# A change to a kernel

A Trainium2 kernel in raw Bass for eight cores. Each change is traced through the code before it is run; then its result is given, and at the end why.

## The inputs

From the reference program:

~~~python
D_MODEL = 1024
BATCH = 4
SEQ = 4096
DEPTH = 1
GRID_W = 64
HEAD_DIM = 64
N_NA_HEADS = D_MODEL // 128
NA_WIDTH = N_NA_HEADS * HEAD_DIM
WIN_H = 8
WIN_W = 16
N_FOURIER_GROUPS = 4
FOURIER_WIDTH = D_MODEL // 2
FOURIER_GROUP_DIM = FOURIER_WIDTH // N_FOURIER_GROUPS
IN_WIDTH = 3 * NA_WIDTH + FOURIER_WIDTH + 2 * D_MODEL
D_FF = 4 * D_MODEL
N_MOD = 6
EPS = 1e-6
def setup_inputs(seed: int = 0) -> dict:
    key = jax.random.key(seed)
    ks = jax.random.split(key, 18)
    f32 = jnp.float32
    def nrm(k, shape, fan_in):
        return jax.random.normal(k, shape, f32) * (fan_in ** -0.5)
    L = DEPTH
    return {
        "x": jax.random.normal(ks[0], (BATCH, SEQ, D_MODEL), f32),
        "c": jax.random.normal(ks[1], (BATCH, D_MODEL), f32),
        "norm1_w": 1.0 + 0.05 * jax.random.normal(ks[2], (L, D_MODEL), f32),
        "norm2_w": 1.0 + 0.05 * jax.random.normal(ks[3], (L, D_MODEL), f32),
        "w_ada": nrm(ks[4], (L, D_MODEL, N_MOD * D_MODEL), D_MODEL) * 0.5,
        "b_ada": 0.02 * jax.random.normal(ks[5], (L, N_MOD * D_MODEL), f32),
        "w_in": nrm(ks[6], (L, D_MODEL, IN_WIDTH), D_MODEL),
        "b_in": 0.02 * jax.random.normal(ks[7], (L, IN_WIDTH), f32),
        "q_norm_w": 1.0 + 0.05 * jax.random.normal(ks[8], (L, HEAD_DIM), f32),
        "k_norm_w": 1.0 + 0.05 * jax.random.normal(ks[9], (L, HEAD_DIM), f32),
        "rpb": 0.1 * jax.random.normal(ks[10], (L, N_NA_HEADS, 2 * WIN_H - 1, 2 * WIN_W - 1), f32),
        "w_na_out": nrm(ks[11], (L, NA_WIDTH, D_MODEL), NA_WIDTH),
        "w_fn_out": nrm(ks[12], (L, FOURIER_WIDTH, D_MODEL), FOURIER_WIDTH),
        "b_fn_out": 0.02 * jax.random.normal(ks[13], (L, D_MODEL), f32),
        "w_o": nrm(ks[14], (L, D_MODEL, D_MODEL), D_MODEL),
        "w_mlp_in": nrm(ks[15], (L, D_MODEL, D_FF), D_MODEL),
        "w_mlp_out": nrm(ks[16], (L, D_FF, D_MODEL), D_FF),
    }
~~~

## The kernel

This version passes the check below. Parts that the changes do not touch are left out, as marked.

~~~python
import contextlib
import numpy as np
import ml_dtypes
import concourse.bass as bass
import concourse.mybir as mybir
from concourse.bass_utils import run_bass_kernel_spmd
F32 = mybir.dt.float32
BF16 = mybir.dt.bfloat16
AF = mybir.ActivationFunctionType
ALU = mybir.AluOpType
AX = mybir.AxisListType
EPS = 1e-6
KB = 1024
ARENA_BYTES = 206 * KB
NEG = -30000.0
# ... lines 16 to 21 stand in the diff
    last = ["q0", "k0", "v0", "q1", "k1", "v1", "q2", "k2", "m0", "q3", "k3", "v2", "K0", "K1", "V0", "K2", "K3", "m1",
            "V1", "v3"]
    groups = [["q0", "q1", "q2", "k0", "q3", "k1", "v0", "k2", "v1", "k3", "v2", "v3"],
              [kind + str(idx) for kind, idx in fold], [kind + str(idx) for kind, idx in qkv], last]
    order = [(g, name) for g, names in enumerate(groups) for name in names]
    base = [[g for g, _ in order].index(i) for i in range(4)]
    inject = {}
    def put(i, *what):
        inject.setdefault(i, []).append(what)
    for g, pairs in enumerate([((0, 2), (4, 3)), ((0, 4), (9, 5)), ((0, 6), (4, 7)), ((0, 8), (7, 9), (13, 10))]):
# ... lines 32 to 44 left out
    for p in range(len(order) + LAG):
        steps += inject.get(p, [])
        if p < len(order):
# ... lines 48 to 50 left out
            steps.append(("P", p, kind, idx, o, j if kind in "qk" else -1, o not in seen))
            seen.add(o)
# ... lines 53 to 55 left out
        if p - LAG in pend:
            steps.append(("Q", pend.pop(p - LAG)))
    return steps
def filler():
    fill = [[] for _ in range(129)]
    fill[0].append(("T", 0, 0))
    fill[1].append(("T", 0, 1))
    for M in range(8):
        b = 2 + 11 * M
        if M < 6:
            fill[b + 1].append(("S", 22 + 2 * M))
            fill[b + 4].append(("S", 23 + 2 * M))
            fill[b + 6].append(("L", 11 + M))
            fill[b + 7].append(("D", 11 + M))
        for t, h, at in ((0, 0, 1), (0, 1, 3), (1, 0, 7), (1, 1, 9)):
            fill[b + at].append(("V", M, t, h, 0))
            fill[b + at + 1].append(("V", M, t, h, 1))
        for t, e, at in ((0, 0, 6), (0, 1, 7), (1, 0, 11), (1, 1, 12)):
            fill[b + at].insert(0, ("X", M, t, e))
        if M < 7:
# ... lines 76 to 86 stand in the diff
    def din(name, shape, dt=F32):
        return nc.dram_tensor(name, list(shape), dt, kind="ExternalInput").ap()
    x_d = din("x", [4096, 1024])
    smalls_d = din("smalls", [128, 115])
    cst_d = din("cst", [128, 896], BF16)
    wada_d = din("w_ada", [1024, 6144])
    bada_d = din("b_ada", [1, 6144])
# ... lines 94 to 100 stand in the diff
    wo_d = din("w_o", [1024, 1024])
    w1_d = din("w1", [1024, 4096])
# ... lines 103 to 108 stand in the diff
    wna_v = wna_d.rearrange("(a p) n -> p a n", p=128)
    wfna_v = wfna_d.rearrange("(a p) n -> p a n", p=128)
    wfnb_v = wfnb_d.rearrange("(a p) n -> p a n", p=128)
    wo_v = wo_d.rearrange("(kc p) n -> p kc n", p=128)
# ... lines 113 to 118 left out
    QK = [s for s in PROJ if s[5] >= 0]
    NQ = len(QK)
    KJ = [s[5] for s in QK if s[2] == "k"]
    NK = len(KJ)
    EVP = {s[1]: n + 1 for n, s in enumerate(s for s in PROJ if s[5] < 0)}
# ... lines 124 to 129 left out
    BEG, END, EVA, EVD = {}, {}, {}, {}
    def use_ends(key, by_act):
        END[key] = len(END) + 1
# ... lines 133 to 136 left out
    for it in range(129):
# ... lines 138 to 151 left out
    with es:
        arena = es.enter_context(nc.sbuf_tensor("arena", [128, ARENA_BYTES // 2], BF16))
        PS_all = es.enter_context(nc.psum_tensor("ps_all", [128, 4096], F32))
        def sem(name):
            return es.enter_context(nc.semaphore(name))
        def V(off, shape, dt):
            n = int(np.prod(shape[1:]))
            esz = 2 if dt == BF16 else 4
            off = int(off)
            assert off % 4 == 0 and off + n * esz <= ARENA_BYTES, (off, shape)
            v = arena[0:shape[0], off // 2:(off + n * esz) // 2]
            if dt == F32:
                v = v.bitcast(F32)
            if len(shape) == 3:
                v = v.rearrange("p (a b) -> p a b", a=shape[1])
            elif len(shape) == 4:
                v = v.rearrange("p (a b c) -> p a b c", a=shape[1], b=shape[2])
            return v
        def bank(k):
            return PS_all[:, k * 512:(k + 1) * 512]
        def pair(k):
            return PS_all[:, k * 1024:(k + 1) * 1024]
# ... lines 174 to 179 left out
        frow = [[cst[:, 384 + (2 * h + e) * 128:512 + (2 * h + e) * 128] for e in range(2)] for h in range(2)]
        smalls = V(1792, [128, 115], F32)
        c_sb, n1w, n2w, bada_pp = smalls[:, 0:8], smalls[:, 8:16], smalls[:, 16:24], smalls[:, 24:72]
        bin_pp, bfn_pp, qkw, svec = smalls[:, 72:104], smalls[:, 104:112], smalls[:, 112:114], smalls[:, 114:115]
# ... lines 184 to 195 left out
        brow = V(3 * KB, [128, 512], BF16)
# ... lines 197 to 200 left out
        hT_own = V(14 * KB, [128, 8, 2048], BF16)
        qT = V(46 * KB, [128, 4, 2048], BF16)
        kT = V(62 * KB, [128, 4, 2304], BF16)
# ... lines 204 to 219 left out
        att = [V(202 * KB + i * KB, [128, 8, 64], BF16) for i in range(2)]
        rec = [V(204 * KB + i * 32, [128, 8], F32) for i in range(2)]
        Ops = [bank(4)[:, 0:260].rearrange("p (a b) -> p a b", a=4),
               bank(5)[:, 0:260].rearrange("p (a b) -> p a b", a=4)]
# ... lines 224 to 238 stand in the diff
        t1 = [V((70 + i * 2) * KB, [128, 512], F32) for i in range(2)]
        t2 = [V((74 + i * 2) * KB, [128, 512], F32) for i in range(2)]
        stgo = [V((155 + i * 4) * KB, [128, 1024], F32) for i in range(2)]
        Wo = V(187 * KB, [128, 8, 1024], BF16)
# ... lines 243 to 252 left out
        s_cst, s_sm, s_gbc = sem("cst_in"), sem("smalls_in"), sem("gbc_in")
        s_wa, s_sc, s_rep = [sem(f"wada_in{i}") for i in range(4)], sem("silu"), sem("silu_rep")
        s_mod, s_m1, s_vk, s_ak = sem("mod1_mm"), sem("mod1_ready"), sem("dve_own"), sem("act_own")
        s_win = {k: sem(f"w{k}_in") for k in "qrkvw"}
        s_ss, s_lnx = sem("x_ss"), sem("x_ln")
        s_x, s_rst, s_xs = [sem(f"x_in{i}") for i in range(3)], sem("x_rstd"), sem("xs_ready")
# ... lines 259 to 270 stand in the diff
        s_xs2, s_tp2, s_h2 = sem("xs2_ready"), sem("tp2_done"), sem("h2T_ready")
        s_w1 = [sem("w1_in0"), sem("w1_in1")]
        s_st2, s_w2 = [sem("w2_in0"), sem("w2_in1")], sem("w2_ready")
        s_u, s_sqf, s_a, s_d, s_ac2, s_out = sem("up_mm"), sem("up_sq"), sem("up_act"), sem("down_mm"), sem("acc_add"), sem("out_done")
# ... lines 275 to 282 left out
        def spare(key):
            return bank(6 + BEG[key] % 2)
        def zcols(k1):
            return Zv[:, k1:k1 + 1] if k1 in (0, 32) else Zv[:, k1:65 - k1:64 - 2 * k1]
        def pe_program(e):
# ... lines 288 to 297 left out
            def transposes(q, half):
                b = 2 * q + half
                tp = bank_bf(b if b < 4 else 0)
                e.wait_ge(s_xs, 2 * q + 2)
# ... lines 302 to 322 left out
            for s in STEPS:
# ... lines 324 to 326 left out
                elif s[0] == "P":
# ... lines 328 to 330 left out
                    if p >= 6:
                        old = PROJ[p - 6]
                        if old[5] >= 0:
                            e.wait_ge(s_qk, old[5] + 1)
# ... lines 335 to 340 left out
                    out = bank(1 + p % 6)
                    hts = hT_own[:, :, o * 512:(o + 1) * 512] if o < 4 else hTh
                    n = 512 if o < 4 else 256
                    if kind in "qk":
                        for kc in range(8):
                            ins = e.matmul(out[:, 0:n], lhsT=Wqkv["qk".index(kind)][:, kc, idx * 128:(idx + 1) * 128],
# ... lines 347 to 359 left out
                    else:
                        e.wait_ge(s_wa2, 16 * (idx + 1))
                        ins = mod2(out, idx)
                    ins.then_inc(s_pj)
                elif s[0] == "Q":
                    j = s[1]
                    n = 512 if QK[j][4] < 4 else 256
                    e.wait_ge(s_sq, j + 1)
                    if j >= 1:
                        e.wait_ge(s_ln, j)
                    e.matmul(bank(7)[:, 0:n], lhsT=bones, rhs=sq[j % 3][:, 0:n], start=True,
# ... lines 371 to 383 stand in the diff
                e.wait_ge(s_fin, 2 * lp + 2)
                spare_free(e, key)
                tpa = spare(key).bitcast(BF16)
                attf = att[lp % 2].rearrange("p a b -> p (a b)")
                for hp in range(4):
                    ins = e.transpose(out=tpa[:, hp * 128:(hp + 1) * 128], in_=attf[:, hp * 128:(hp + 1) * 128],
                                      identity=ident)
                ins.then_inc(s_mu)
            def fill(f):
                if f[0] == "T":
                    _, M, half = f
                    e.wait_ge(s_xs, 2 * (9 + M) + 2)
# ... lines 396 to 402 left out
                    ins.then_inc(s_mu)
                elif f[0] == "V":
# ... lines 405 to 410 left out
                    for kc in range(4 * part, 4 * part + 4):
                        lhsT = hTs[M % 2][:, kc, t * 128:(t + 1) * 128] if h == 1 else hT_own[:, kc, 2 * M + t::16]
                        ins = e.matmul(spare(key), lhsT=lhsT, rhs=Wup[:, kc, :], start=(kc == 0), stop=(kc == 7))
                    if part == 1:
                        ins.then_inc(s_mu)
                elif f[0] == "X":
# ... lines 417 to 419 left out
                    e.matmul(spare(f), lhsT=frow[0][x], rhs=Vb[2 * t], start=True, stop=False)
                    e.matmul(spare(f), lhsT=frow[1][x], rhs=Vb[2 * t + 1], start=False, stop=True).then_inc(s_mu)
                elif f[0] == "m":
                    e.wait_ge(s_wa2, 16 * (f[1] + 1))
                    spare_free(e, f)
# ... lines 425 to 450 stand in the diff
                e.wait_ge(s_P, it + 1)
                if h % 4 == 0 and lp >= 1:
                    e.wait_ge(s_fin, 2 * (lp - 1) + h // 4 + 1)
                c1, nt = max(lp + 2, 3), 4 if lp < 2 else 5
                for jj in range(nt):
                    ins = e.matmul(Ops[h // 4][:, h % 4, :], lhsT=Pb[it % 4][:, jj * 128:(jj + 1) * 128],
                                   rhs=Vaug[:, c1 - jj, h, :], start=(jj == 0), stop=(jj == nt - 1))
                ins.then_inc(s_PV)
                if h == 3 and lp > 0:
                    att_tp(lp - 1)
            att_tp(15)
# ... lines 462 to 468 stand in the diff
            for it in range(32):
                oc, tb = it // 4, it % 4
# ... lines 471 to 482 stand in the diff
                             stop=(hp == 3))
                for gq in range(4):
                    ins = e.matmul(bank(kb + 3), lhsT=Wfn[:, gq, oA], rhs=YT[:, gq, cols], start=(gq == 0),
                                   stop=(gq == 3))
# ... lines 487 to 502 left out
            for g in range(16):
                if g >= 2:
                    e.wait_ge(s_acc, g - 1)
                for half in range(2):
                    hc = slice(half * 512, (half + 1) * 512)
                    for oc in range(8):
                        ins = e.matmul(pair(g % 2)[:, hc], lhsT=mT[:, oc, g * 128:(g + 1) * 128], rhs=Wo[:, oc, hc],
                                       start=(oc == 0), stop=(oc == 7))
# ... lines 511 to 514 left out
            def up(i):
# ... lines 516 to 518 left out
                for fc in range(8):
# ... lines 520 to 522 left out
                    for kc in range(8):
                        ins = e.matmul(bank(n % 4), lhsT=W1q[qt % 2][:, kc, fc * 128:(fc + 1) * 128],
# ... lines 525 to 548 left out
        def act_program(e):
# ... lines 550 to 553 left out
            def rnorm(q):
                st = stat[:, 2 * q:2 * q + 2]
                e.wait_ge(s_ss, 2 * q + 2)
                e.activation(out=st, in_=st, func=AF.Ln, scale=1.0, bias=eps1k).then_inc(s_lnx)
                e.wait_ge(s_lnx, q + 1)
                e.activation(out=st, in_=st, func=AF.Exp, scale=-0.5).then_inc(s_rst)
# ... lines 560 to 568 left out
            for s in STEPS:
# ... lines 570 to 574 left out
                elif s[0] == "P" and s[5] >= 0:
# ... lines 576 to 581 left out
                    e.activation(out=sq[j % 3][:, 0:n], in_=bank(1 + p % 6)[:, 0:n], func=AF.Square,
                                 bias=bin_pp[:, bcol:bcol + 1], scale=1.0).then_inc(s_sq)
                elif s[0] == "Q":
# ... lines 585 to 588 left out
                    if j >= 2:
                        e.wait_ge(s_qk, j - 1)
                    e.activation(out=rs, in_=bank(7)[:, 0:n], func=AF.Ln, scale=1.0, bias=eps64).then_inc(s_ln)
                    e.wait_ge(s_ln, j + 1)
                    e.activation(out=rs, in_=rs, func=AF.Exp, scale=-0.5).then_inc(s_rs)
                elif s[0] == "E":
                    h = s[1]
                    e.wait_ge(s_bt[h], 16)
# ... lines 597 to 603 stand in the diff
            def fill(f):
                if f[0] == "S":
                    e.wait_ge(s_ss, f[1])
                    square(f[1])
                elif f[0] == "L":
                    rnorm(f[1])
                elif f[0] == "V" and f[4] == 1:
                    _, M, t, h, _ = f
                    e.wait_ge(s_mu, END[f[:4]])
                    if M >= 1:
                        e.wait_ge(s_mu, END[("X", M - 1, t, 1)])
                    e.activation(out=Vb[2 * t + h], in_=spare(f[:4]), func=AF.Copy).then_inc(s_mA)
                elif f[0] == "X" and f[3] == 1:
                    _, M, t, _ = f
                    e.wait_ge(s_mu, END[f])
                    if M >= 1:
                        e.wait_ge(s_x1w[t], 32 * M)
                    e.activation(out=X1b[t][:, 1, :], in_=spare(f), func=AF.Copy).then_inc(s_mA)
                elif f[0] == "Z":
                    k1 = f[1]
                    w = 1 if k1 in (0, 32) else 2
                    zin = spare(f).rearrange("p (b s g l) -> p b s g l", b=2, s=2, l=8)
                    e.wait_ge(s_mu, END[f])
                    if k1 == 0:
                        e.wait_ge(s_PV, 96)
                    e.activation(out=zcols(k1)[64:128], in_=zin[64:128, 1, 0:w], func=AF.Copy).then_inc(s_zB)
            e.wait_ge(s_qk, NQ)
            exp(0)
            exp(1)
            for it in range(128):
                if it + 2 < 128:
                    exp(it + 2)
                for f in FILL[it]:
                    fill(f)
            for f in FILL[128]:
                fill(f)
            for it in range(32):
                oc, kb, st = it // 4, 4 * (it % 2), it % 2
# ... lines 642 to 644 left out
                e.activation(out=sa[st], in_=bank(kb), func=AF.Sigmoid, bias=bin_pp[:, 16 + oc:17 + oc],
                             scale=1.0).then_inc(s_sa)
                e.activation(out=sbg[st], in_=bank(kb + 1), func=AF.Sigmoid, bias=bin_pp[:, 24 + oc:25 + oc],
                             scale=1.0).then_inc(s_sb)
            e.wait_ge(s_wo, 8)
            for g in range(16):
# ... lines 651 to 655 left out
                e.activation(out=st, in_=st, func=AF.Ln, scale=1.0, bias=eps1k).then_inc(s_ak)
                own += 1
                e.wait_ge(s_ak, own)
                e.activation(out=st, in_=st, func=AF.Exp, scale=-0.5).then_inc(s_ak)
# ... lines 660 to 663 left out
                e.activation(out=xs2[g % 4], in_=acc[g], func=AF.Copy, scale=st).then_inc(s_xs2)
            for n in range(128):
# ... lines 666 to 668 left out
                e.activation(out=sqf[n % 2], in_=bank(n % 4), func=AF.Square).then_inc(s_sqf)
        def dve_program(e):
# ... lines 671 to 683 left out
            def scale_x(q):
                e.wait_ge(s_rst, q + 1)
                if q >= 11:
                    e.wait_ge(s_mu, END[("T", q - 11, 1)])
                elif q >= 2:
                    e.wait_ge(s_tp, 2 * (q - 2) + 2)
                for n in (2 * q, 2 * q + 1):
                    e.tensor_scalar(out=xs[n % 4], in0=xin[n % 3], scalar1=stat[:, n:n + 1], scalar2=None,
                                    op0=ALU.mult).then_inc(s_xs)
# ... lines 693 to 695 left out
            e.tensor_tensor(out=ppx[:, 0:16], in0=bank(7)[:, 0:16], in1=bada_pp[:, 0:16], op=ALU.add).then_inc(s_vk)
            own += 1
            e.wait_ge(s_vk, own)
            e.scalar_tensor_tensor(out=gs1, in0=ppx[:, 8:16], scalar=1.0, in1=n1w32, op0=ALU.add,
                                   op1=ALU.mult).then_inc(s_m1)
            e.wait_ge(s_m1, 1)
            def mod2(out, i, signal):
                sec, half = (4 + i) // 2, (4 + i) % 2
                if sec in (2, 5):
# ... lines 705 to 707 left out
                    e.tensor_tensor(out=dst, in0=out, in1=dst, op=ALU.add).then_inc(signal)
                else:
                    c0 = (sec - 1) * 8 + half * 4
                    e.tensor_tensor(out=ppx[:, c0:c0 + 4], in0=out[:, 0:4],
                                    in1=bada_pp[:, sec * 8 + half * 4:sec * 8 + half * 4 + 4], op=ALU.add).then_inc(signal)
            for s in STEPS:
# ... lines 714 to 727 left out
                elif s[0] == "P":
# ... lines 729 to 733 left out
                    if kind == "v":
                        e.tensor_copy(out=Vaug[:, 4 * o + idx, :, 0:64],
                                      in_=bank(k).rearrange("p (a b) -> p a b", a=8)).then_inc(s_pe_ev)
                    elif kind == "w":
                        e.tensor_copy(out=Wup[:, idx, :], in_=bank(k)).then_inc(s_pe_ev)
                    elif kind == "b":
                        e.tensor_copy(out=brow[64:65, :], in_=bank(k)[64:65, :]).then_inc(s_pe_ev)
                    else:
                        mod2(bank(k), idx, s_pe_ev)
                elif s[0] == "Q":
# ... lines 744 to 755 left out
                    e.scalar_tensor_tensor(out=dst, in0=bank(1 + p % 6)[:, 0:n], scalar=bin_pp[:, bcol:bcol + 1],
                                           in1=rstd[j % 2][:, 0:n], op0=ALU.add, op1=ALU.mult).then_inc(s_qk)
            def probs(it):
                lp, h = ITEMS[it]
                e.wait_ge(s_ex, it + 1)
                if it < 8:
                    e.wait_ge(s_bte, h + 1)
# ... lines 763 to 774 left out
            def att_norm(lp, half):
                hs = slice(half * 4, half * 4 + 4)
                e.wait_ge(s_rec, 2 * lp + half + 1)
                if lp >= 2 and half == 0:
                    e.wait_ge(s_mu, END[("att", lp - 2)])
                e.tensor_tensor(out=att[lp % 2][:, hs, :], in0=Ops[half][:, :, 0:64],
                                in1=bc(rec[lp % 2][:, hs].unsqueeze(2), [128, 4, 64]), op=ALU.mult).then_inc(s_fin)
            def att_out(lp):
                key = ("att", lp)
                e.wait_ge(s_mu, END[key])
                e.tensor_tensor(out=attT[:, :, lp * 128:(lp + 1) * 128],
                                in0=spare(key).bitcast(BF16)[:, 0:512].rearrange("p (a b) -> p a b", a=4),
                                in1=bc(bin_pp[:, 8:12].unsqueeze(2), [128, 4, 128]), op=ALU.add).then_inc(s_mD)
            def fill(f):
                if f[0] == "T":
                    _, M, half = f
                    tp = spare(f).bitcast(BF16)
                    e.wait_ge(s_mu, END[f])
                    if half == 0:
                        if M >= 2:
                            e.wait_ge(s_mu, END[("V", M - 2, 1, 1)])
                        else:
                            e.wait_ge(s_pj, NP)
                    for k in range(4):
                        kc = 4 * half + k
                        ins = e.tensor_scalar(out=hTs[M % 2][:, kc, :], in0=tp[:, k * 256:(k + 1) * 256],
                                              scalar1=gs1[:, kc:kc + 1], scalar2=sh1[:, kc:kc + 1], op0=ALU.mult,
                                              op1=ALU.add)
# ... lines 803 to 805 left out
                elif f[0] == "X" and f[3] == 0:
                    _, M, t, _ = f
                    e.wait_ge(s_mu, END[f])
                    if M >= 1:
                        e.wait_ge(s_x1w[t], 32 * M)
                    e.tensor_copy(out=X1b[t][:, 0, :], in_=spare(f)).then_inc(s_mD)
                elif f[0] == "m":
                    e.wait_ge(s_mu, END[f])
                    mod2(spare(f), f[1], s_mD)
                elif f[0] == "Z":
# ... lines 816 to 828 stand in the diff
            for it, (lp, h) in enumerate(ITEMS):
                if h == 4:
                    att_rec(lp, 0)
                if h == 0 and lp >= 1:
# ... lines 833 to 839 left out
                for f in FILL[it]:
                    fill(f)
# ... lines 842 to 846 left out
            for f in FILL[128]:
                fill(f)
            e.wait_ge(s_mD, len(EVD))
            e.scalar_tensor_tensor(out=gs2, in0=ppx[:, 24:32], scalar=1.0, in1=n2w32, op0=ALU.add,
                                   op1=ALU.mult).then_inc(s_m2)
            for it in range(32):
                oc, kb, st = it // 4, 4 * (it % 2), it % 2
# ... lines 854 to 856 left out
                e.tensor_tensor(out=t1[st], in0=bank(kb + 2), in1=sa[st], op=ALU.mult).then_inc(s_t1)
                e.wait_ge(s_sb, it + 1)
                e.scalar_tensor_tensor(out=t2[st].rearrange("p (l c) -> p l c", l=8),
                                       in0=bank(kb + 3).rearrange("p (c l) -> p l c", l=8),
                                       scalar=bfn_pp[:, oc:oc + 1], in1=sbg[st].rearrange("p (l c) -> p l c", l=8),
                                       op0=ALU.add, op1=ALU.mult).then_inc(s_t2)
            e.wait_ge(s_m2, 1)
            def h2(q):
                for half in range(2):
                    b = 2 * q + half
                    e.wait_ge(s_tp2, b + 1)
                    for k in range(4):
                        kc = 4 * half + k
                        ins = e.tensor_scalar(out=h2T[:, kc, q * 256:(q + 1) * 256],
                                              in0=bank_bf(4 + half)[:, k * 256:(k + 1) * 256],
                                              scalar1=gs2[:, kc:kc + 1], scalar2=sh2[:, kc:kc + 1], op0=ALU.mult,
                                              op1=ALU.add)
                    ins.then_inc(s_h2)
            for g in range(16):
                e.wait_ge(s_C, g + 1)
                e.wait_ge(s_xr[g % 4], 16 * (g // 4 + 1))
                e.tensor_tensor(out=acc[g], in0=pair(g % 2), in1=acc[g], op=ALU.add).then_inc(s_acc)
# ... lines 879 to 881 left out
            def relu2(i):
                if i >= 2:
                    e.wait_ge(s_d, 8 * (i - 1))
                for fc in range(8):
                    n = 8 * i + fc
                    e.wait_ge(s_sqf, n + 1)
                    e.scalar_tensor_tensor(out=aTq[i % 2][:, fc, :], in0=bank(n % 4), scalar=0.0, in1=sqf[n % 2],
                                           op0=ALU.is_gt, op1=ALU.mult).then_inc(s_a)
            relu2(0)
            for i in range(16):
# ... lines 892 to 894 left out
                for tl in range(4):
                    for half in range(2):
                        n, g = 8 * i + 2 * tl + half, 4 * tb + tl
                        hc = slice(half * 512, (half + 1) * 512)
# ... lines 899 to 901 left out
                        e.tensor_tensor(out=acc[g][:, hc], in0=bank(4 + n % 4), in1=acc[g][:, hc], op=ALU.add).then_inc(s_ac2)
        def pool_program(e):
            for nb in range(4):
                e.dma_start(out=wada_buf[nb], in_=wada_v[:, :, nb * 512:(nb + 1) * 512]).then_inc(s_wa[nb], 16)
            for i in range(2):
                e.dma_start(out=Wqkv[0][:, :, 256 * i:256 * i + 256],
                            in_=win_v[:, :, 256 * i:256 * i + 256]).then_inc(s_win["qr"[i]], 16)
            for i, kind in ((1, "k"), (2, "v")):
                for hf in range(2):
                    ks = slice(4 * hf, 4 * hf + 4)
                    e.dma_start(out=Wqkv[i][:, ks, :], in_=win_v[:, ks, i * 512:(i + 1) * 512]).then_inc(s_win[kind], 16)
            def wada2_in(i):
                e.dma_start(out=wada2, in_=wada_v[:, :, (4 + i) * 512:(5 + i) * 512]).then_inc(s_wa2, 16)
            for s in STEPS:
                if s[0] == "P":
                    p = s[1]
                    if p == 4:
                        e.wait_ge(s_pj, 4)
                        for hf in range(2):
                            gs = slice(2 * hf, 2 * hf + 2)
                            e.dma_start(out=wuT[:, gs, :], in_=wuT_v[:, gs, :]).then_inc(s_win["w"], 16)
                    elif p in (16, 20):
                        e.wait_ge(s_pj, p)
                        for h in range(p - 16, p - 12):
                            e.dma_start(out=btab[:, h, :], in_=btab_d[:, h * BT_HEAD:(h + 1) * BT_HEAD]).then_inc(s_bt[h], 16)
                    elif p == PWB + 2:
                        e.wait_ge(s_pj, PWB + 1)
                        wada2_in(0)
                    elif p - 1 in PM:
                        e.wait_ge(s_pj, p)
                        wada2_in(1 + PM.index(p - 1))
                elif s[0] == "Q" and s[1] in KJ:
                    j = s[1]
                    i, (_, p, _, idx, o, _, _) = KJ.index(j), QK[j]
                    n = 512 if o < 4 else 256
                    e.wait_ge(s_qk, j + 1)
                    e.tensor_scalar(out=kT[:, idx, o * 512:o * 512 + n], in0=kf[i % 2][:, 0:n], scalar1=kw8, scalar2=None,
# ... lines 939 to 956 stand in the diff
                e.wait_ge(s_t1, it + 1)
                e.wait_ge(s_t2, it + 1)
                e.tensor_tensor(out=mT[:, it // 4, (it % 4) * 512:(it % 4 + 1) * 512], in0=t1[it % 2], in1=t2[it % 2],
                                op=ALU.add).then_inc(s_m)
                if it % 3 == 2 and nwo < 8:
                    e.wait_ge(s_so[nwo % 2], 16 * (nwo // 2 + 1))
                    e.tensor_tensor(out=Wo[:, nwo, :], in0=stgo[nwo % 2], in1=gate1_bc, op=ALU.mult).then_inc(s_wo)
# ... lines 964 to 966 left out
                    e.dma_start(out=W1q[qt % 2][:, kc, :],
                                in_=w1_v[:, kc, qt * 1024:(qt + 1) * 1024]).then_inc(s_w1[qt % 2], 16)
            def w2(qt, fc):
                i = qt * 8 + fc
# ... lines 971 to 976 stand in the diff
            e.wait_ge(s_C, 16)
            for qt in range(1, 4):
                if qt >= 2:
                    e.wait_ge(s_u, 32 * (qt - 1))
# ... lines 981 to 985 left out
        def sp_program(e):
            e.dma_start(out=smalls, in_=smalls_d).then_inc(s_sm, 16)
            e.dma_start(out=cst, in_=cst_d).then_inc(s_cst, 16)
            def x_in(n):
                if n >= 3:
                    e.wait_ge(s_xs, n - 2)
# ... lines 992 to 1001 left out
            def rows_out(M, t):
                e.wait_ge(s_mD, EVD[("X", M, t, 0)])
                e.wait_ge(s_mA, EVA[("X", M, t, 1)])
# ... lines 1005 to 1040 stand in the diff
                e.dma_start(out=stgo[i % 2], in_=wo_v[:, i, :]).then_inc(s_so[i % 2], 16)
            def w2_in(i):
                if i >= 2:
                    e.wait_ge(s_w2, i - 1)
# ... lines 1045 to 1048 left out
            for g in range(16):
                if g >= 4:
                    e.wait_ge(s_acc, g - 3)
                e.dma_start(out=acc[g], in_=x_d[g * 128:(g + 1) * 128, :]).then_inc(s_xr[g % 4], 16)
# ... lines 1053 to 1077 left out
def _rows(hf):
    return np.arange(64) if hf == 0 else np.arange(63, -1, -1)
def _bias_tables(rpb, hf):
    R = _rows(hf)
# ... lines 1082 to 1084 left out
    cs = np.clip(qcol - 8, 0, 48)
    colok = (kcol[:, None] >= cs[None, :]) & (kcol[:, None] <= cs[None, :] + 15)
    cidx = np.clip(kcol[:, None] - qcol[None, :] + 15, 0, 30)
    for n, (lp, m) in enumerate([(0, m) for m in range(6, 2, -1)] + [(2, m) for m in range(4, -6, -1)]):
        for a in range(2):
            e = m % 2
            krow, qrow = R[2 * lp + e + m + a], R[2 * lp + e]
# ... lines 1092 to 1095 left out
            blk = np.where(colok[None], vals, NEG).astype(np.float32)
            tab[a * 64:(a + 1) * 64, :, n * 64:(n + 1) * 64] = blk.transpose(1, 0, 2)
    return np.ascontiguousarray(tab.reshape(128, 8 * BT_HEAD))
_DFT_CACHE = {}
def _dft_tables(hf):
    if hf in _DFT_CACHE:
        return _DFT_CACHE[hf]
    R = _rows(hf)
    frow = np.zeros((128, 2, 2, 2, 64))
    kp = np.arange(64)
# ... lines 1106 to 1112 stand in the diff
    n2 = np.arange(64)
    tw = np.zeros((33, 128, 2, 2, 32))
    for k1 in range(33):
        for s in range(2):
            k = (k1 if s == 0 else 64 - k1) + 64 * R[:32]
            th = 2 * np.pi * ((n2[:, None] * k[None, :]) % 4096) / 4096.0
            sg = 1.0 if s == 0 else -1.0
            tw[k1, 0:64, 0, s] = np.cos(th) * scale
            tw[k1, 64:128, 0, s] = sg * np.sin(th) * scale
            tw[k1, 0:64, 1, s] = np.sin(th) * scale
# ... lines 1123 to 1131 stand in the diff
    return np.ascontiguousarray(np.asarray(v, np.float32).reshape(n, 128).T)
_NC_CACHE = {}
def make_in_maps(inputs):
    f = lambda k: np.asarray(inputs[k], np.float32)
# ... lines 1136 to 1139 left out
    fc = np.where(cc[None, :] <= 64, np.cos(2 * np.pi * np.outer(cc, cc) / 128.0),
                  -np.sin(2 * np.pi * np.outer(cc, cc - 64) / 128.0))
    bones = np.zeros((128, 128))
    bones[:64, :64] = 1.0
    bones[64:, 64:] = 1.0
    ia = np.where(cc <= 64, cc, cc - 64)
    ib = (128 - ia) % 128
    svec = np.where((cc == 0) | (cc == 64), 0.0, np.where(cc < 64, 1.0, -1.0)).astype(np.float32)[:, None]
    w_fn = f("w_fn_out")[0].reshape(4, 128, 1024)
    w_in = f("w_in")[0]
    shared = {
        "w_ada": np.ascontiguousarray(f("w_ada")[0]),
        "b_ada": np.ascontiguousarray(f("b_ada")[0].reshape(1, 6144)),
        "w_in": np.ascontiguousarray(w_in),
        "wu_t": np.ascontiguousarray(w_in[:, 1536:2048].T),
        "w_na": np.ascontiguousarray(f("w_na_out")[0]),
        "wfn_a": np.ascontiguousarray(w_fn[:, ia].reshape(512, 1024)),
        "wfn_b": np.ascontiguousarray(w_fn[:, ib].reshape(512, 1024)),
        "w_o": np.ascontiguousarray(f("w_o")[0]),
        "w1": np.ascontiguousarray(f("w_mlp_in")[0]),
        "w2": np.ascontiguousarray(f("w_mlp_out")[0]),
    }
    qkw = np.stack([np.tile(f("q_norm_w")[0], 2), np.tile(f("k_norm_w")[0], 2)], axis=1)
    btabs = [_bias_tables(rpb, hf) for hf in range(2)]
    in_maps = []
    for core in range(8):
# ... lines 1166 to 1172 stand in the diff
            [_pp(c[b], 8), _pp(f("norm1_w")[0], 8), _pp(f("norm2_w")[0], 8), _pp(f("b_ada")[0], 48),
             _pp(f("b_in")[0], 32), _pp(f("b_fn_out")[0], 8), qkw, svec], axis=1))
# ... lines 1175 to 1181 stand in the diff
    out = np.empty((4, 4096, 1024), dtype)
    for core in range(8):
        b, hf = core // 2, core % 2
        R = _rows(hf)[:32]
        o = np.asarray(results[core]["out"]).reshape(32, 64, 1024)
        out[b].reshape(64, 64, 1024)[R] = o
    return out
def kernel(**inputs):
# ... lines 1190 to 1193 left out
    res = run_bass_kernel_spmd(nc, in_maps, core_ids=list(range(8)))
    return assemble(res.results)
~~~

## The check

Each version is built for the chip and then run in the instruction-level simulator with its race detector on. The run must end, and the outputs must be finite and agree with the reference within bounds. A version can fail by a data race, a semaphore race, a deadlock, NaN or inf, wrong values, a read of memory that it has not written, or a refusal by the build. The simulator fills memory that was never written with NaN and refuses most reads of bytes that still belong to an earlier tile.

## Change 1, to the kernel above

~~~diff
--- before.py
+++ after.py
@@ -16,6 +16,7 @@
 LAG = 2
 BT_PARTS = (((0, 0, 256), (256, 384, 256)), ((0, 128, 128), (128, 384, 384)), ((0, 256, 640),))
 BT_HEAD = 896
+ZORD = [0, 32] + list(range(1, 32))
 def phase_a_steps():
     qkv = [(kind, idx) for idx in range(4) for kind in "qkv"]
     fold = [x for i in range(8) for x in (qkv[i], ("w", i))] + [("b", 0)] + qkv[8:]
@@ -76,11 +77,11 @@
             fill[b + 5].append(("T", M + 1, 0))
             fill[b + 10].append(("T", M + 1, 1))
     for i in range(6):
-        fill[8 + 16 * i].append(("m", 2 + i))
-    for k1 in range(33):
-        fill[min(97 + k1, 128)].append(("Z", k1))
+        fill[8 + 10 * i].append(("m", 2 + i))
+    for i, k1 in enumerate(ZORD):
+        fill[102 + 26 * i // 33].append(("Z", k1))
     for r in range(8):
-        fill[98 + 3 * r].append(("F", r))
+        fill[73 + 3 * r].append(("F", r))
     return fill
 def build_program():
     nc = bass.Bass("TRN2", target_bir_lowering=False)
@@ -94,7 +95,8 @@
     win_d = din("w_in", [1024, 4096])
     wuT_d = din("wu_t", [512, 1024])
     btab_d = din("btab", [128, 8 * BT_HEAD])
-    tw_d = din("tw", [11, 128, 384], BF16)
+    tw_d = din("tw", [16, 128, 256], BF16)
+    twb_d = din("twb", [1, 128], BF16)
     wna_d = din("w_na", [512, 1024])
     wfna_d = din("wfn_a", [512, 1024])
     wfnb_d = din("wfn_b", [512, 1024])
@@ -103,6 +105,7 @@
     w2_d = din("w2", [4096, 1024])
     out_d = nc.dram_tensor("out", [2048, 1024], F32, kind="ExternalOutput").ap()
     S_d = nc.dram_tensor("scr_rows", [64, 64, 512], BF16, kind="Internal").ap()
+    S_v = S_d.rearrange("(k h) n c -> k (h n) c", h=2)
     win_v = win_d.rearrange("(kc p) n -> p kc n", p=128)
     wuT_v = wuT_d.rearrange("(g p) n -> p g n", p=128)
     wada_v = wada_d.rearrange("(kc p) n -> p kc n", p=128)
@@ -224,15 +227,18 @@
         hTs = [V((131 + i * 4) * KB, [128, 8, 256], BF16) for i in range(2)]
         Vb = [V((80 + i) * KB, [128, 512], BF16) for i in range(4)]
         X1b = [V((139 + i * 2) * KB, [128, 2, 512], BF16) for i in range(2)]
-        Xc = [V(155 * KB + i * 3840, [128, 3, 512], BF16) for i in range(2)]
-        Tc = [V(155 * KB + i * 3840 + 3072, [128, 3, 128], BF16) for i in range(2)]
+        XC_OFF = [155 * KB, 155 * KB + 2560, 155 * KB + 5120, 187 * KB, 187 * KB + 2560]
+        Xc = [V(o, [128, 2, 512], BF16) for o in XC_OFF]
+        Tc = [V(o + 2048, [128, 2, 128], BF16) for o in XC_OFF]
+        twb = V(205 * KB, [128, 128], BF16)
         YT = V(80 * KB, [128, 4, 2048], BF16)
         Zv = YT.rearrange("p g (b c l) -> p c (g b) l", b=4, c=64)
-        WgA = V(163 * KB, [128, 8, 1024], BF16)
-        WgB = V(131 * KB, [128, 8, 1024], BF16)
+        WgA = [V(o * KB, [128, 8, 256], BF16) for o in (171, 175, 163, 167)]
+        WgB = [V(o * KB, [128, 8, 256], BF16) for o in (143, 139, 131, 135)]
         Wna = V(147 * KB, [128, 4, 1024], BF16)
         Wfn = V(179 * KB, [128, 4, 1024], BF16)
-        stga, stgb = V(187 * KB, [128, 512], F32), V(189 * KB, [128, 512], F32)
+        stga = [V(o * KB, [128, 512], F32) for o in (187, 191)]
+        stgb = [V(o * KB, [128, 512], F32) for o in (189, 84)]
         mT = V(96 * KB, [128, 8, 2048], BF16)
         sa = [V((62 + i * 2) * KB, [128, 512], F32) for i in range(2)]
         sbg = [V((66 + i * 2) * KB, [128, 512], F32) for i in range(2)]
@@ -259,12 +265,12 @@
         s_tp, s_tpe = sem("tp_done"), sem("hT_ready")
         s_pj, s_pe_ev = sem("proj_done"), sem("proj_out")
         s_sq, s_bn, s_ln, s_rs, s_qk, s_kw = sem("qk_sq"), sem("qk_sum"), sem("qk_ln"), sem("qk_rstd"), sem("qk_normed"), sem("k_weighted")
-        s_bt, s_bte, s_wa2, s_m2 = [sem(f"btab_in{i}") for i in range(8)], sem("btab_exp"), sem("wada2_in"), sem("mod2_ready")
+        s_twb, s_bt, s_bte, s_wa2, s_m2 = sem("twb_in"), [sem(f"btab_in{i}") for i in range(8)], sem("btab_exp"), sem("wada2_in"), sem("mod2_ready")
         s_S, s_ex, s_P, s_PV = sem("scores"), sem("exp"), sem("probs"), sem("pv")
         s_rec, s_fin = sem("att_rec"), sem("att_norm")
         s_mu, s_mA, s_mD = sem("spare_mm"), sem("spare_act"), sem("spare_dve")
-        s_x1w, s_xc, s_zB = [sem("x1_out0"), sem("x1_out1")], [sem("xc_in0"), sem("xc_in1")], sem("z_lower")
-        s_wna, s_wg, s_wf, s_wfn = sem("wna_in"), sem("wg_in"), sem("wf_in"), sem("wfn_ready")
+        s_x1w, s_xc, s_zB = [sem("x1_out0"), sem("x1_out1")], [sem(f"xc_in{i}") for i in range(5)], sem("z_lower")
+        s_wna, s_wg, s_wf, s_wfn = sem("wna_in"), [sem(f"wg_in{i}") for i in range(4)], [sem("wf_in0"), sem("wf_in1")], sem("wfn_ready")
         s_mg, s_sa, s_sb, s_t1, s_t2, s_m = sem("mg_mm"), sem("sig_a"), sem("sig_b"), sem("mg_t1"), sem("mg_t2"), sem("mT_ready")
         s_so, s_wo = [sem("wo_in0"), sem("wo_in1")], sem("wo_ready")
         s_xr, s_C, s_acc = [sem(f"xr_in{i}") for i in range(4)], sem("wo_mm"), sem("acc_x1")
@@ -371,13 +377,15 @@
                              stop=True).then_inc(s_bn)
             def scores(it):
                 lp, h = ITEMS[it]
-                c1, hp, pr = max(lp + 2, 3), h // 2, slice(64 * (h % 2), 64 * (h % 2) + 64)
+                c1, hp = max(lp + 2, 3), h // 2
                 if it >= 2:
-                    e.wait_ge(s_ex, it - 1)
+                    e.wait_ge(s_ex, it)
                 for jj in range(4 if lp < 2 else 5):
-                    ins = e.matmul(pair(it % 2)[:, jj * 128:(jj + 1) * 128],
-                                   lhsT=kT[pr, hp, (c1 - jj) * 128:(c1 - jj + 1) * 128],
-                                   rhs=qT[pr, hp, lp * 128:(lp + 1) * 128], start=True, stop=True)
+                    for t in range(2):
+                        pr = slice(64 * t, 64 * t + 64)
+                        ins = e.matmul(pair(t)[:, jj * 128:(jj + 1) * 128],
+                                       lhsT=kT[pr, hp, (c1 - jj) * 128:(c1 - jj + 1) * 128],
+                                       rhs=qT[pr, hp, lp * 128:(lp + 1) * 128], start=True, stop=True)
                 ins.then_inc(s_S)
             def att_tp(lp):
                 key = ("att", lp)
@@ -425,26 +433,27 @@
                     mod2(spare(f), f[1]).then_inc(s_mu)
                 elif f[0] == "Z":
                     k1 = f[1]
-                    c, sl = k1 // 3, k1 % 3
-                    kk = 64 if k1 in (0, 32) else 128
-                    if sl == 0:
-                        e.wait_ge(s_xc[c % 2], 48 * (c // 2 + 1))
+                    c, sl = k1 % 32 // 2, k1 % 2
+                    rows = slice(64 if k1 == 32 else 0, 64 if k1 == 0 else 128)
+                    if k1 == 0:
+                        e.wait_ge(s_twb, 16)
+                    if k1 % 2 == 0:
+                        e.wait_ge(s_xc[c % 5], 32 * (c // 5 + 1))
                     spare_free(e, f)
                     for g in range(4):
                         gs = slice(g * 128, (g + 1) * 128)
                         zo = spare(f).rearrange("p (t g l) -> p g t l", t=4, g=4)[:, g]
-                        ins = e.matmul(zo, lhsT=Xc[c % 2][0:kk, sl, gs], rhs=Tc[c % 2][0:kk, sl, :],
+                        ins = e.matmul(zo, lhsT=Xc[c % 5][rows, sl, gs], rhs=Tc[c % 5][rows, sl, :],
                                        start=True, stop=(k1 != 0))
                         if k1 == 0:
-                            ins = e.matmul(zo, lhsT=brow[64:65, gs], rhs=Tc[0][64:65, 0, :], start=False, stop=True)
+                            ins = e.matmul(zo, lhsT=brow[64:65, gs], rhs=twb[64:65, :], start=False, stop=True)
                     ins.then_inc(s_mu)
             e.wait_ge(s_qk, NQ)
             e.wait_ge(s_kw, NK)
             e.wait_ge(s_pe_ev, len(EVP))
             scores(0)
-            scores(1)
             for it, (lp, h) in enumerate(ITEMS):
-                if it + 2 < 128:
+                if it % 2 == 0 and it + 2 < 128:
                     scores(it + 2)
                 for f in FILL[it]:
                     fill(f)
@@ -462,7 +471,6 @@
             for f in FILL[128]:
                 fill(f)
             e.wait_ge(s_ex, 128)
-            e.wait_ge(s_wg, 128)
             e.wait_ge(s_wna, 16)
             e.wait_ge(s_wfn, 8)
             e.wait_ge(s_mD, len(EVD))
@@ -471,12 +479,15 @@
                 kb = 4 * (it % 2)
                 cols = slice(tb * 512, (tb + 1) * 512)
                 oA = slice(oc * 128, (oc + 1) * 128)
+                oG = slice((oc % 2) * 128, (oc % 2 + 1) * 128)
+                if it % 8 == 0:
+                    e.wait_ge(s_wg[it // 8], 32)
                 if it >= 2:
                     e.wait_ge(s_t2, it - 1)
                 for kc in range(8):
-                    e.matmul(bank(kb), lhsT=WgA[:, kc, oA], rhs=hT_own[:, kc, cols], start=(kc == 0), stop=(kc == 7))
+                    e.matmul(bank(kb), lhsT=WgA[oc // 2][:, kc, oG], rhs=hT_own[:, kc, cols], start=(kc == 0), stop=(kc == 7))
                 for kc in range(8):
-                    e.matmul(bank(kb + 1), lhsT=WgB[:, kc, oA], rhs=hT_own[:, kc, cols], start=(kc == 0),
+                    e.matmul(bank(kb + 1), lhsT=WgB[oc // 2][:, kc, oG], rhs=hT_own[:, kc, cols], start=(kc == 0),
                              stop=(kc == 7))
                 for hp in range(4):
                     e.matmul(bank(kb + 2), lhsT=Wna[:, hp, oA], rhs=attT[:, hp, cols], start=(hp == 0),
@@ -597,7 +608,7 @@
                     e.activation(out=btab[:, h, :], in_=btab[:, h, :], func=AF.Exp).then_inc(s_bte)
             def exp(it):
                 nk = 512 if it < 16 else 640
-                e.wait_ge(s_S, it + 1)
+                e.wait_ge(s_S, it // 2 + 1)
                 if it >= 3:
                     e.wait_ge(s_P, it - 2)
                 e.activation(out=tmpS[it % 3][:, 0:nk], in_=pair(it % 2)[:, 0:nk], func=AF.Exp).then_inc(s_ex)
@@ -816,13 +827,13 @@
                     k1 = f[1]
                     w = 1 if k1 in (0, 32) else 2
                     zin = spare(f).rearrange("p (b s g l) -> p b s g l", b=2, s=2, l=8)
-                    e.wait_ge(s_zB, k1 + 1)
+                    e.wait_ge(s_zB, ZORD.index(k1) + 1)
                     e.tensor_copy(out=zcols(k1)[0:65], in_=zin[0:65, 0, 0:w]).then_inc(s_mD)
                 elif f[0] == "F":
                     r = f[1]
-                    e.wait_ge(s_wf, 32 * (r + 1))
-                    e.scalar_tensor_tensor(out=Wfn[:, r // 2, (r % 2) * 512:(r % 2 + 1) * 512], in0=stgb, scalar=svec,
-                                           in1=stga, op0=ALU.mult, op1=ALU.add).then_inc(s_wfn)
+                    e.wait_ge(s_wf[r % 2], 32 * (r // 2 + 1))
+                    e.scalar_tensor_tensor(out=Wfn[:, r // 2, (r % 2) * 512:(r % 2 + 1) * 512], in0=stgb[r % 2], scalar=svec,
+                                           in1=stga[r % 2], op0=ALU.mult, op1=ALU.add).then_inc(s_wfn)
             e.wait_ge(s_qk, NQ)
             probs(0)
             probs(1)
@@ -939,18 +950,24 @@
                                     op0=ALU.mult).then_inc(s_kw)
             e.wait_ge(s_pj, NP)
             e.dma_start(out=Wna, in_=wna_v).then_inc(s_wna, 16)
+            e.dma_start(out=WgB[0], in_=win_v[:, :, 3072:3328]).then_inc(s_wg[0], 16)
+            e.wait_ge(s_qk, NQ)
+            e.dma_start(out=twb[64:65, :], in_=twb_d).then_inc(s_twb, 16)
             for i in range(3, 8):
                 e.wait_ge(s_mu, END[("m", i - 1)])
                 wada2_in(i)
+            e.wait_ge(s_mu, END[("m", 7)])
+            for i in range(2):
+                e.dma_start(out=WgA[i], in_=win_v[:, :, 2048 + 256 * i:2304 + 256 * i]).then_inc(s_wg[i], 16)
             e.wait_ge(s_mu, END[("V", 7, 1, 1)])
-            e.wait_ge(s_mu, END[("m", 7)])
             e.wait_ge(s_x1w[0], 32 * 8)
             e.wait_ge(s_x1w[1], 32 * 8)
-            for kc in range(0, 8, 2):
-                e.dma_start(out=WgA[:, kc:kc + 2, :], in_=win_v[:, kc:kc + 2, 2048:3072]).then_inc(s_wg, 16)
-                e.dma_start(out=WgB[:, kc:kc + 2, :], in_=win_v[:, kc:kc + 2, 3072:4096]).then_inc(s_wg, 16)
+            e.wait_ge(s_xc[15 % 5], 32 * (15 // 5 + 1))
+            for i in range(1, 4):
+                if i >= 2:
+                    e.dma_start(out=WgA[i], in_=win_v[:, :, 2048 + 256 * i:2304 + 256 * i]).then_inc(s_wg[i], 16)
+                e.dma_start(out=WgB[i], in_=win_v[:, :, 3072 + 256 * i:3328 + 256 * i]).then_inc(s_wg[i], 16)
             e.wait_ge(s_PV, 128)
-            e.wait_ge(s_wfn, 8)
             e.wait_ge(s_mD, len(EVD))
             nwo = 0
             for it in range(32):
@@ -971,6 +988,7 @@
                 e.wait_ge(s_st2[i % 2], 16 * (i // 2 + 1))
                 e.tensor_tensor(out=W2q[qt % 2][:, fc, :], in0=stg2[i % 2], in1=gate2_bc, op=ALU.mult).then_inc(s_w2)
             e.wait_ge(s_mg, 32)
+            e.wait_ge(s_xr[3], 16)
             w1(0)
             for fc in range(8):
                 w2(0, fc)
@@ -1005,36 +1023,37 @@
                 for c in range(2):
                     e.dma_start(out=S_d[:, 2 * M + t + 16 * c::32, :],
                                 in_=X1b[t][64 * c:64 * c + 64]).then_inc(s_x1w[t], 16)
-            for M in range(8):
+            def wfn_in(r):
+                if r >= 2:
+                    e.wait_ge(s_wfn, r - 1)
+                cs = slice((r % 2) * 512, (r % 2 + 1) * 512)
+                e.dma_start(out=stga[r % 2], in_=wfna_v[:, r // 2, cs]).then_inc(s_wf[r % 2], 16)
+                e.dma_start(out=stgb[r % 2], in_=wfnb_v[:, r // 2, cs]).then_inc(s_wf[r % 2], 16)
+            def cols_in(c):
+                i = c % 5
+                if c >= 5:
+                    e.wait_ge(s_mu, END[("Z", 2 * (c - 5) + 1)])
+                e.dma_start(out=Xc[i], in_=S_v[2 * c:2 * c + 2].rearrange("k p c -> p k c")).then_inc(s_xc[i], 16)
+                e.dma_start(out=Tc[i].rearrange("p a b -> p (a b)"), in_=tw_d[c]).then_inc(s_xc[i], 16)
+            for M in range(6):
                 if M >= 1:
                     rows_out(M - 1, 1)
                 rows_out(M, 0)
                 for n in (24 + 2 * M, 25 + 2 * M):
                     if n < 34:
                         x_in(n)
-            rows_out(7, 1)
+            rows_out(5, 1)
+            e.wait_ge(s_xs, 34)
+            for r in range(8):
+                wfn_in(r)
+                if r % 2 == 1:
+                    rows_out(6 + r // 4, r // 2 % 2)
             e.wait_ge(s_x1w[0], 32 * 8)
             e.wait_ge(s_x1w[1], 32 * 8)
-            def cols_in(c):
-                if c >= 2:
-                    e.wait_ge(s_mu, END[("Z", 3 * (c - 2) + 2)])
-                ks = slice(1 if c == 0 else 0, 2 if c == 10 else 3)
-                e.dma_start(out=Xc[c % 2][0:64], in_=S_d[3 * c:3 * c + 3].rearrange("k n c -> n k c")).then_inc(s_xc[c % 2], 16)
-                e.dma_start(out=Xc[c % 2][64:128, ks, :],
-                            in_=S_d[32 + 3 * c + ks.start:32 + 3 * c + ks.stop].rearrange("k n c -> n k c")).then_inc(s_xc[c % 2], 16)
-                e.dma_start(out=Tc[c % 2].rearrange("p a b -> p (a b)"), in_=tw_d[c]).then_inc(s_xc[c % 2], 16)
-            def wfn_in(r):
-                if r >= 1:
-                    e.wait_ge(s_wfn, r)
-                cs = slice((r % 2) * 512, (r % 2 + 1) * 512)
-                e.dma_start(out=stga, in_=wfna_v[:, r // 2, cs]).then_inc(s_wf, 16)
-                e.dma_start(out=stgb, in_=wfnb_v[:, r // 2, cs]).then_inc(s_wf, 16)
-            e.wait_ge(s_xs, 34)
-            for c in range(11):
+            e.wait_ge(s_wfn, 8)
+            for c in range(16):
                 cols_in(c)
-                if c < 8:
-                    wfn_in(c)
-            e.wait_ge(s_mu, END[("Z", 32)])
+            e.wait_ge(s_mu, END[("Z", ZORD[-1])])
             for i in range(8):
                 if i >= 2:
                     e.wait_ge(s_wo, i - 1)
@@ -1106,7 +1125,8 @@
     for i in range(128):
         for h in range(2):
             n1 = R[i // 4 + 32 * h]
-            phi = np.where(kp <= 32, np.cos(2 * np.pi * n1 * kp / 64.0), -np.sin(2 * np.pi * n1 * (kp - 32) / 64.0))
+            kq = np.where(kp == 1, 32, kp // 2)
+            phi = np.where((kp % 2 == 0) | (kp == 1), np.cos(2 * np.pi * n1 * kq / 64.0), -np.sin(2 * np.pi * n1 * kq / 64.0))
             frow[i, h, (i // 2) % 2, i % 2] = phi
     frow = frow.reshape(128, 512)
     scale = 1.0 / np.sqrt(4096.0 * 128.0)
@@ -1123,9 +1143,11 @@
             tw[k1, 64:128, 1, s] = -sg * np.cos(th) * scale
     tw[0, 64:128] = 0.0
     tw[32, 64:128] = 0.0
-    tw[0, 64, 0, 0, :] = np.where(R[:32] == 0, 4096.0 * scale, 0.0)
-    tw = tw.reshape(11, 3, 128, 128).transpose(0, 2, 1, 3).reshape(11, 128, 384)
-    res = frow.astype(ml_dtypes.bfloat16), np.ascontiguousarray(tw.astype(ml_dtypes.bfloat16))
+    twb = np.zeros((1, 2, 2, 32))
+    twb[0, 0, 0] = np.where(R[:32] == 0, 4096.0 * scale, 0.0)
+    tw[0, 64:128] = tw[32, 0:64]
+    tw = tw[:32].reshape(16, 2, 128, 128).transpose(0, 2, 1, 3).reshape(16, 128, 256)
+    res = [t.astype(ml_dtypes.bfloat16) for t in (frow, np.ascontiguousarray(tw), twb.reshape(1, 128))]
     _DFT_CACHE[hf] = res
     return res
 def _pp(v, n):
@@ -1166,7 +1188,7 @@
         b, hf = core // 2, core % 2
         R = _rows(hf)
         xl = np.ascontiguousarray(x[b].reshape(64, 64, 1024)[R].reshape(4096, 1024))
-        frow, tw = _dft_tables(hf)
+        frow, tw, twb = _dft_tables(hf)
         m = dict(shared)
         m["x"] = xl
         m["smalls"] = np.ascontiguousarray(np.concatenate(
@@ -1175,7 +1197,7 @@
         m["cst"] = np.ascontiguousarray(np.concatenate(
             [np.eye(128), bones, fc, frow.astype(np.float64)], axis=1).astype(ml_dtypes.bfloat16))
         m["btab"] = btabs[hf]
-        m["tw"] = tw
+        m["tw"], m["twb"] = tw, twb
         in_maps.append(m)
     return in_maps
 def assemble(results, dtype=np.float32):
~~~

### Trace

1. Hunks in order.
- `ZORD` is added; `m` fills move to 8+10i, Z to 102..127, F to 73+3r.
- `tw` becomes [16,128,256]; `twb` [1,128] and the view `S_v` are new.
- Xc/Tc become five slots; twb is at 205 KB; WgA/WgB are split into four 4 KB parts each; stga/stgb are doubled.
- Semaphores: s_twb, five s_xc, four s_wg, two s_wf.
- PE: `scores` does two heads per call; Z takes new rows; the merge waits per Wg part.
- ACT waits `s_S` at it//2+1. DVE takes the Z index from ZORD and F double-buffers.
- Pool loads Wg earlier in pieces and adds a wait on s_xr[3]. SP is reordered.
- Host: frow row order, tw packing, twb.

2. Scores, first trip. `scores(0)` writes head 0 into pair(0) (banks 0,1) and head 1 into pair(1) (banks 2,3), then one `ins.then_inc(s_S)`. exp(0) and exp(1) both wait 1. At it=0, scores(2) waits `s_ex` 2, so both pairs have been read. Middle: it=50 calls scores(52), which waits 52, so exp(50) and exp(51) are done; exps 52 and 53 wait s_S 27, and that is the 27th call. Last: it=124 calls scores(126), making 64 increments; exp(127) wants 64.

3. Do the two row tiles collide? t=0 uses partitions 0-63 and t=1 uses 64-127, so they may run together. The Trainium skill's PSUM page forbids different row tiles in one bank at once. pair(0) and pair(1) share no bank, and jj=4 lands in bank 1 or 3. The increment on the last matmul covers all, because the TensorE page says matmuls complete in program order.

4. Can the coarser wait lock up? PE at even it wants exp(it+1), which ACT issues before FILL[it-1] and after FILL[it-2]; it needs `s_P` it-1, so probs up to it-2. PE has already issued every fill through it-1. If a PE fill in slot j needs ACT's FILL[j], ACT first needs exp(j+2): for even j that pair was issued at the top of PE's slot j, for odd j in slot j-1. No cycle closes.

5. Moving `m`: a V use spans two slots on a spare bank, and there are two spare banks. Two other uses between its parts would ask for the open bank. The m slots are 8,18,28,38,48,58. V first parts are at b+1, b+3, b+7, b+9 with b=2+11M: M=3 gives 36,38,42,44 and M=5 gives 58,60,64,66. So 38 and 58 each have m between the parts. An `att_tp` would add a second use only in a slot with remainder 3 mod 8; 38 leaves 6 and 58 leaves 2. X is inserted at the front of a list, and none falls in slot 39 or 59. One use between: the other bank serves. The old m at 88 sat inside V(7,1,1) in just this way. The builder of BEG/END is left out, but it follows FILL.

6. wada2 has one buffer: Pool reloads i after END of m(i-1), and PE waits 16*(idx+1). The count is unchanged.

7. Z order. 26*32//33=25, so the last Z is in slot 127. ZORD runs 0,32,1,2,..,31. For k1=32, c = 32%32//2 = 0 and sl=0, rows 64:128; for k1=0, rows 0:64; for k1=1, c=0, sl=1. Slot 0 is last read by k1=1, and `cols_in(5)` waits END of Z(2*0+1=1). For c=15 the wait is Z(21), the last reader of c=10. s_xc[0] then stands at 4*32=128, the Pool's `32 * (15 // 5 + 1)`. Each slot's next DMA follows its reader, so the thresholds cannot be met by mixed rounds.

8. Do the numbers agree? `S_v` row k holds rows 2k and 2k+1 of S_d over n. frow gives kp=0 cos 0, kp=1 cos 32, kp=2q cos q, kp=2q+1 -sin q. Thus Xc partitions 0-63 hold the real part and 64-127 the imaginary part of k1; slot 0 holds DC and 32. `tw[0, 64:128] = tw[32, 0:64]` comes after the zeroing and before `tw[:32]`, which packs to [c,p,k,128], matching Tc. Operands of k1=32 both start at partition 64. The bias row moves to `twb[0, 0, 0]`, laid out as tw's first 32 columns were; it is loaded to partition 64, where `brow[64:65, gs]` also starts, and PE waits s_twb 16.

9. Z evacuation: ACT increments s_zB in ZORD order and DVE waits `ZORD.index(k1) + 1`, so the overlap at row 64 stays ordered. k1=0 is still first and carries the `s_PV` 96 wait; at slot 102 PE has issued 102 PVs.

10. SP order and F. wfn_in(r) waits s_wfn r-1, that is F(r-2). After r=1,3,5,7 come rows (6,0),(6,1),(7,0),(7,1); their X fills end at slots 75, 80, 86, 91. F(2) at 79 needs only row (6,0); F(4) at 85 needs (6,1) at 80; F(6) at 91 needs (7,0) at 86. X(7,1) at 90 needs rows (6,1), behind wfn_in(3), which needs F(1) at 76. No circle. x_in 32 and 33 are issued at M=4, so dropping M=6,7 loses none.

11. Overlaps. stga/stgb cover 187-193 and 84-86; Xc slots 3,4 cover 187-192. SP waits `s_wfn` 8 before cols_in. YT at 80 is written only after Z, hence after F. Xc slot 2 ends at 162.5 KB, below WgA at 163. Wo at 187 is written after Pool's `s_mD` wait, which includes the last Z; that also covers the removed s_wfn wait. stgo at 155 waits END of Z(31).

12. Wg parts. WgB[0] at 143 is loaded after `s_pj` NP, like Wna at 147; X1b ends at 143. WgA[0,1] at 171-179 wait m(7). WgA[2,3] and WgB[1..3] wait V(7), and x1w covers X1b at 139. The earlier tenants of 143, 171, 191 and 205 KB stand in lines left out; the waits suit phase weights and wada2, but this cannot be read off. PE waits s_wg[i] 32, two DMAs each; `oG` selects 128 of 256 columns and oc//2 equals it//8.

13. Pool's `s_xr[3]` 16: SP issues the loads of acc[0..3] with no s_acc wait, and stgo is served by the eight Wo steps at it=2..23. The w2_in calls before acc are unseen; only a third one would wait on Pool. No printed line makes it lock.

14. Every printed count closes. The riskiest access is the early reuse of memory: stga[1] at 191 KB and WgA[0] at 171 KB. The waits on `s_xs` 34 and on END of m(7) stand before them, and `e.wait_ge(s_wfn, 8)` closes the reuse by Xc and YT. A data race with an unseen buffer is the remaining risk. The forecast is a pass.

Verdict before the run: it passes the check (chance of passing: 80 in 100).

### Result

The version passed the check. It also gave the right result on a Trainium2 chip.

## Why change 1 passed

A near version deadlocked:

~~~text
DeadlockException: Deadlock detected!
simulate(): machine quiescent with 5 timeline(s) still parked — deadlock:
  Core 0: PE is stuck at I-3017 (EventSemaphore, just before kernel.py:446): twb_in (Sem135) is 0 and must be >= 16. Nothing found on this core adds to it.
  Core 0: SP is stuck at I-11240 (EventSemaphore, just before kernel.py:1033): spare_mm (Sem153) is 98 and must be >= 101. PE I-3027 (Matmult, kernel.py:449) would add 1, but comes 10 instructions after I-3017, where PE is stuck; 36 more instructions would add to it.
[cut]
~~~

From that version to this one:

~~~diff
--- before.py
+++ after.py
@@ -951,4 +951,7 @@
             e.wait_ge(s_pj, NP)
             e.dma_start(out=Wna, in_=wna_v).then_inc(s_wna, 16)
+            e.dma_start(out=WgB[0], in_=win_v[:, :, 3072:3328]).then_inc(s_wg[0], 16)
+            e.wait_ge(s_qk, NQ)
+            e.dma_start(out=twb[64:65, :], in_=twb_d).then_inc(s_twb, 16)
             for i in range(3, 8):
                 e.wait_ge(s_mu, END[("m", i - 1)])
~~~

The place that could most easily break is the new operand `twb`. The bias row used to arrive inside chunk 0 of `tw`; now PE's first Z fill has its own `e.wait_ge(s_twb, 16)`. Exactly one printed line feeds that semaphore, Pool's `e.dma_start(out=twb[64:65, :], in_=twb_d).then_inc(s_twb, 16)`. Before it Pool waits only on `s_pj`, which PE's own projections raise, and on `s_qk`, whose full count PE itself awaits before attention, and it stands before Pool's waits on the fills and on `s_xc[15 % 5]`, so it cannot depend on Z.

The near version lacks that DMA, and the message says so: `twb_in` is 0, "Nothing found on this core adds to it". SP waits for 101 on `spare_mm`, which is `END[("Z", 1)]`, the wait of `cols_in(5)`. With 98 done, Z(0), Z(32) and Z(1) make 99, 100 and 101, so SP is stuck only because PE is.

The same lines load `WgB[0]`. Without them `s_wg[0]` would get one DMA, 16, and PE's merge wait for 32 could never be met; no run reached that point. The deciding rule comes from code and message: a wait needs increments that reach its threshold without depending on anything the waiter does after that wait.

The trace in hindsight. The forecast was right. Step 8 came nearest to the decisive place: it noted that `twb` is loaded to partition 64 and that PE waits for 16. It did not quote the Pool line that increments `s_twb` or place it ahead of Pool's later waits, and step 14 ranked other accesses as riskier. Step 7's `cols_in(5)` wait is the one on which SP stopped in the near version. Step 12 counted two DMAs for each `s_wg`. Steps 12 and 13 rested on left-out lines for earlier tenants and for early `w2_in` calls; step 5 rested partly on the unseen builder of BEG and END. The pass settles those doubts for the simulated schedule.

To carry over. To carry over: when a constant moves out of a shared load into its own buffer with its own semaphore, find the one DMA that increments it and check that nothing it waits on depends on anything the consumer does after its wait.
